# A change to a kernel

A Trainium2 kernel in Tile. Each change is traced through the code before it is run; then its result is given, and at the end why.

## The inputs

From the reference program:

~~~python
D_MODEL = 1024
BATCH = 1
SEQ = 512
DEPTH = 1
HEAD_DIM = 64
D_ATTN = D_MODEL // 2
D_RWKV = D_MODEL - D_ATTN
D_MIX = D_ATTN + D_RWKV
N_ATTN_HEADS = D_ATTN // HEAD_DIM
N_RWKV_HEADS = D_RWKV // HEAD_DIM
DILATED_BRANCHES = ((128, 1), (512, 4), (2048, 16))
Q_BLOCK = 128
LORA_DECAY = 32
LORA_AAA = 32
LORA_MV = 32
LORA_GATE = 96
D_FF = 4 * D_MODEL
NORM_EPS = 1e-6
GN_EPS = 64e-5
N_SHIFT = 3 * D_RWKV + LORA_DECAY + LORA_AAA + LORA_GATE
N_COLS_FIRST = 3 * D_ATTN + N_SHIFT
N_COLS_REST = N_COLS_FIRST + LORA_MV
N_ATTN_HEADS_2 = 8
ATTN_WIDTH = N_ATTN_HEADS_2 * HEAD_DIM
POOL_WIDTH = D_MODEL - ATTN_WIDTH
POOL_WINDOWS = (2, 4, 8, 16)
N_POOL_GROUPS = len(POOL_WINDOWS)
POOL_GROUP = POOL_WIDTH // N_POOL_GROUPS
IN_WIDTH = 3 * ATTN_WIDTH + POOL_WIDTH
MOBA_BLOCK = 256
MOBA_TOPK = 3
QUERY_CHUNK = 32
D_FF_2 = 4 * D_MODEL
EPS = 1e-6
_drawn_inputs = setup_inputs
def setup_inputs(seed=0):
    out = dict(first_inputs(seed))
    for name, value in second_inputs(seed + 1).items():
        if name != "x":
            out[name + "_2"] = value
    return out
def setup_inputs(seed=0):
    import zlib
    import numpy as np
    out = dict(_drawn_inputs(seed))
    spreads = {}
    factors = {'decay_up': 4.921,
     'aaa_a0': 3.62,
     'gn_w': 3.133,
     'gn_b': 8.0,
     'norm_mix_2': 7.107,
     'pool_scale_2': 21.851,
     'norm_mlp_2': 19.055,
     'norm_final_2': 7.401}
    for name, (base, spread) in spreads.items():
        noise = np.random.default_rng([zlib.crc32(name.encode()), seed]).standard_normal(out[name].shape)
        drawn = base * np.exp(spread * noise) if base else spread * noise
        out[name] = __import__('jax').numpy.asarray(drawn.astype(out[name].dtype))
    for name, factor in factors.items():
        out[name] = (out[name] * factor).astype(out[name].dtype)
    return out
~~~

## The kernel

This version passes the check below. Parts that the changes do not touch are left out, as marked.

~~~python
import math
from contextlib import ExitStack
import concourse.bass as bass
import concourse.tile as tile
from concourse import mybir
from concourse._compat import with_exitstack
from concourse.masks import make_identity
F32 = mybir.dt.float32
F32R = mybir.dt.float32r
I32 = mybir.dt.int32
AF = mybir.ActivationFunctionType
OP = mybir.AluOpType
AX = mybir.AxisListType
S, D, DA, DFF = 512, 1024, 512, 4096
NT = S // 128
KD = D // 128
H, HD = 8, 64
C = 64
NCH = S // C
DECAY = math.exp(-0.5)
# ... lines 21 to 27 left out
):
    nc = tc.nc
    mm = nc.tensor.matmul
    V, A, G = nc.vector, nc.scalar, nc.gpsimd
    const = ctx.enter_context(tc.tile_pool(name="const", bufs=1))
    sb = ctx.enter_context(tc.tile_pool(name="sb", bufs=1))
    ps = ctx.enter_context(tc.tile_pool(name="ps", bufs=8, space=bass.MemoryType.PSUM))
    ctx.enter_context(tc.manual_schedule())
# ... lines 36 to 42 stand in the diff
        return sb.tile([128, w], F32, tag="small", bufs=10, name=name)
    def pt(shape, name):
        return ps.tile(shape, F32, tag="p", name=name)
# ... lines 46 to 52 stand in the diff
            while live:
                for g in list(live):
                    try:
                        next(g)
                        yield
# ... lines 58 to 73 stand in the diff
    def w_load():
        j = done["load"]
        if j < len(plan):
            src, shape = plan[j]
            r = sb.tile(shape, F32, tag="raw", bufs=RAW, name="raw")
            nc.sync.dma_start(r, src)
            raws[j] = r
            done["load"] += 1
    def w_split():
        j = done["split"]
        if j < len(plan):
            shape = plan[j][1]
            h = sb.tile(shape, F32R, tag="wh", bufs=WB, name="wh")
            l = sb.tile(shape, F32R, tag="wl", bufs=WB, name="wl")
            r = raws.pop(j)
            A.copy(h, r)
            V.tensor_tensor(l, r, h.bitcast(F32), op=OP.subtract)
            parts[j] = (h, l)
            done["split"] += 1
            w_load()
    def w_next():
        i = done["use"]
        while done["load"] < min(len(plan), i + 1):
            w_load()
        while done["split"] < min(len(plan), i + WB):
            w_split()
        done["use"] += 1
        return parts.pop(i)
    def p_cols(w, c0, n=128):
        plan.append((w[:, c0:c0 + n].rearrange("(k p) c -> p k c", p=128), [128, 8, n]))
    def p_rows(w, r0, nr, c0, n):
        plan.append((w[r0:r0 + nr, c0:c0 + n].rearrange("(k p) c -> p k c", p=128), [128, nr // 128, n]))
# ... lines 106 to 110 left out
    for i in range(4, 8):
        p_cols(w1, i * 128)
    for g in range(4):
        p_rows(w1, g * 256, 256, 1024, 512)
    p_cols(w1, 3072)
    p_cols(w1, 3104)
# ... lines 117 to 126 stand in the diff
                for r in range(2):
                    for m in range(NA):
                        p_cols(wu, m * 128)
            for m in range(NA if half == 0 else 0, 16):
                p_cols(wu, half * 2048 + m * 128)
            for c in range(2):
# ... lines 133 to 139 stand in the diff
            p_cols(w2, i * 128)
    for i in range(4, 8):
        p_cols(w2, i * 128)
    for g in range(4):
        p_rows(w2, g * 256, 256, 1024, 512)
    for i in range(4):
# ... lines 146 to 148 left out
    def mm3(o, lh, ll, rh, rl, first, last):
        mm(o, lh, rh, start=first, stop=False)
        mm(o, lh, rl, start=False, stop=False)
        mm(o, ll, rh, start=False, stop=last)
    class Pair:
        def __init__(self, n, name):
            self.h, self.l = [], []
            for _ in range(n // 4):
                self.h.append(b8([128, 4, 512], F32R, name + "h"))
                self.l.append(b8([128, 4, 512], F32R, name + "l"))
        def hi(self, k, a=0, b=512):
            return self.h[k // 4][:, k % 4, a:b]
        def lo(self, k, a=0, b=512):
            return self.l[k // 4][:, k % 4, a:b]
    def rstd_of(ss, w, n, eps):
        v = small(w, "var")
        V.tensor_scalar(v, ss, 1.0 / n, eps, op0=OP.mult, op1=OP.add)
        r = small(w, "rstd")
        G.tensor_tensor(r, v, mhalf[:, :w], op=OP.pow)
        return r
    def transpose_to(src, pair, k0, t, n=4):
        p = pt([128, n, 128], "tp")
        for k in range(n):
            nc.tensor.transpose(p[:, k, :], src[:, k * 128:(k + 1) * 128], ident)
        yield
        q = k0 // 4
        ho = pair.h[q][:, k0 % 4:k0 % 4 + n, t * 128:(t + 1) * 128]
        lo = pair.l[q][:, k0 % 4:k0 % 4 + n, t * 128:(t + 1) * 128]
        A.copy(ho, p)
        yield
        V.tensor_tensor(lo, p, ho.bitcast(F32), op=OP.subtract)
        yield
    def norm_T(src, gain, pair, t):
        h = t4([128, D], "hn")
        ss = small(1, "ss")
        A.activation(h, src, AF.Square, accum_out=ss)
        yield
        r = rstd_of(ss, 1, D, 1e-6)
        yield
        V.scalar_tensor_tensor(h, src, r, gain, op0=OP.mult, op1=OP.mult)
        yield
        for q in range(2):
            yield from transpose_to(h[:, q * 512:(q + 1) * 512], pair, 4 * q, t)
# ... lines 192 to 218 stand in the diff
    make_identity(nc, ident)
# ... lines 220 to 226 stand in the diff
        return prm[:, i:i + 1]
    def delta_to(d):
        G.iota(d, pattern=[[-1, 512]], base=384, channel_multiplier=1, allow_small_or_imprecise_dtypes=True)
    def constants():
        p = pt([128, 128], "pp")
        nc.tensor.transpose(p[:, :NPR], prow, ident[:NPR, :NPR])
        V.tensor_copy(prm, p[:, :NPR])
        V.tensor_scalar(omu, prm[:, PMU:PMU + 14], -1.0, 1.0, op0=OP.mult, op1=OP.add)
        yield
        G.memset(masko, 1.0)
        for hf in range(2):
            rows = masko[hf * 64:hf * 64 + 64]
            G.affine_select(out=rows[:, 0:64], in_=rows[:, 0:64], pattern=[[1, 64]],
# ... lines 240 to 251 stand in the diff
        di = t2([128, 512], "di", I32)
        dm = t2([128, 512], "dm", I32)
        cnt = t2([128, 512], "cnt")
        tmp = t2([128, 512], "tmp")
        V.tensor_copy(di, delta)
        yield
        V.tensor_scalar(cnt, delta, 128.0, None, op0=OP.is_le)
# ... lines 259 to 266 left out
        V.tensor_scalar(m1, cnt, 0.0, BIG, op0=OP.is_equal, op1=OP.mult)
        yield
        for n in (2, 3):
            V.tensor_scalar(tmp, cnt, float(n), -math.log(n), op0=OP.is_equal, op1=OP.mult)
            yield
            V.tensor_add(m1, m1, tmp)
            yield
        V.tensor_scalar(tmp, delta, 0.0, BIG, op0=OP.is_lt, op1=OP.mult)
# ... lines 275 to 286 stand in the diff
        for g in range(4):
            wh, wl = w_next()
            for kk in range(2):
                k = 2 * g + kk
                for t in range(NT):
                    a, b_ = t * 128, (t + 1) * 128
                    mm3(pv[t], pair.hi(k, a, b_), pair.lo(k, a, b_), wh[:, kk], wl[:, kk], k == 0, k == KD - 1)
                    pull(rate)
        for t in range(NT):
            A.copy(dst[:, t, :], pv[t])
    def proj_qk(pair, rate=1):
        q = b8([128, 4, 512], F32, "qT")
        k = b8([128, 4, 512], F32, "kT")
        for a, b in ((0, 256), (256, 512)):
# ... lines 301 to 448 stand in the diff
            i, h = units[u]
            n = (i + 1) * 128
            ft, r0 = h // 2, (h % 2) * 64
            if h == 0:
                den[i], mxs[i] = small(8, "den"), small(8, "max")
            p = pt([128, 512], "sc")
# ... lines 455 to 459 left out
            A.activation(s[:, :n], s[:, :n], AF.Exp, bias=mxs[i][:, h:h + 1], scale=-1.0,
                         accum_out=den[i][:, h:h + 1])
            sc[u] = s
        def trans(u):
            i, h = units[u]
            s = sc.pop(u)
            p = pt([128, 4, 128], "ptp")
            for j in range(i + 1):
                nc.tensor.transpose(p[:, j, :], s[:, j * 128:(j + 1) * 128], ident)
            pT[u] = t2([128, 4, 128], "pT")
            (A.copy if h % 2 else V.tensor_copy)(pT[u][:, :i + 1], p[:, :i + 1])
        def values(u):
            i, h = units[u]
            if h == 0:
                pvs[i] = pt([128, 8, 64], "pv")
            t = pT.pop(u)
            for j in range(i + 1):
                mm(pvs[i][:, h, :], t[:, j, :], vt[:, j, h * 64:h * 64 + 64], start=(j == 0), stop=(j == i))
            if h == H - 1:
                rden = small(8, "rden")
                V.reciprocal(rden, den[i])
                o = t2([128, 8, 64], "ao")
# ... lines 482 to 502 stand in the diff
    def chunk_products():
        for c in range(NCH):
            if c % 2 == 0:
                om.append(b8([128, 16, 128], F32, "om"))
            for par in range(2):
                r0 = par * 64
# ... lines 509 to 517 left out
            for b_ in range(2):
                r0 = rb + 32 * b_
# ... lines 520 to 522 left out
    def inverse():
# ... lines 524 to 535 left out
        for j in range(31):
# ... lines 537 to 539 left out
                            ti[:, j:j + 1, 0:ncol].to_broadcast([128, ni, ncol]), op=OP.mult)
            V.tensor_tensor(ti[:, j + 1:, 0:ncol], ti[:, j + 1:, 0:ncol], o, op=OP.subtract)
            yield
        nc.sync.dma_start(scr_t, ti[0:64])
        V.tensor_scalar(gin, ti.rearrange("p i c -> p c i"), -1.0, None, op0=OP.mult)
        nc.sync.dma_start(scr_q.rearrange("b u s t -> (b u) s t"), gin)
# ... lines 546 to 551 stand in the diff
        for par in range(2):
            G.memset(th[par * 64 + 32:par * 64 + 64, :, 0:32], 0.0)
            for b_ in range(2):
                r0 = par * 64 + b_ * 32
# ... lines 556 to 571 stand in the diff
            for par in range(2):
                q0 = par * 64 + 32
                (A.copy if par else V.tensor_copy)(fs[q0:q0 + 32, e], p[q0:q0 + 32])
# ... lines 575 to 584 stand in the diff
                q0 = par * 64
                V.tensor_scalar(th[q0:q0 + 32].rearrange("p (i e) t -> p i e t", e=2)[:, :, e, 32:64],
                                p[q0:q0 + 32], -1.0, None, op0=OP.mult)
# ... lines 588 to 626 stand in the diff
        def bc(ap):
            return ap[:, :, None].to_broadcast([128, 8, 64])
        bv = t2([128, 4, 2, 64], "bv")
        for ee in range(2):
            r0 = 64 * ee
# ... lines 632 to 639 left out
        V.tensor_reduce(mean, y, axis=AX.X, op=OP.add)
        yield
        V.tensor_scalar(mean, mean, 1.0 / HD, None, op0=OP.mult)
        V.tensor_tensor(y, y, bc(mean), op=OP.subtract)
        yield
        j = t2([128, 8, 64], "ysq")
        A.activation(j, y, AF.Square)
        yield
        var = small(8, "var")
# ... lines 649 to 658 stand in the diff
        yield
        V.tensor_tensor(yf, yf, bvf, op=OP.add)
        yield
# ... lines 662 to 780 stand in the diff
            A.activation(r[:, a:b], p[:, a:b], AF.Relu)
            V.tensor_tensor(r[:, a:b], r[:, a:b], r[:, a:b], op=OP.mult)
            A.copy(f.hi(m, a, b), r[:, a:b])
            V.tensor_tensor(f.lo(m, a, b), r[:, a:b], f.hi(m, a, b).bitcast(F32), op=OP.subtract)
        for half in range(2):
# ... lines 786 to 789 left out
            for m, a, b in jobs:
                if a == 256 or m == NA:
                    drain()
                squares(m, proj_feat(pair, a, b, rate if half == 0 and a == 0 and b == 256 else 1), f, a, b)
            for c in range(2):
                for ts in (((0, 1), (2, 3)) if half and c else ((0, 1, 2, 3),)):
                    po = {t: pt([128, 512], "pd") for t in ts}
                    for g in range(8):
                        wh, wl = w_next()
# ... lines 799 to 804 left out
                    for t in ts:
                        o = acc[t][:, c * 512:c * 512 + 512]
                        if first and half == 0:
                            A.copy(o, po[t])
                        else:
                            V.tensor_tensor(o, po[t], o, op=OP.add)
# ... lines 811 to 824 stand in the diff
    hp = gains["h"]
    qT, kT = proj_qk(hp, 2)
# ... lines 827 to 833 stand in the diff
        delta_to(delta)
        V.tensor_scalar(m1, delta, 0.0, BIG * 100, op0=OP.is_lt, op1=OP.mult)
        yield
        V.tensor_add(m1, delta, m1)
        yield
# ... lines 839 to 842 left out
        G.iota(icnt, pattern=[[1, 16]], base=1, channel_multiplier=0, allow_small_or_imprecise_dtypes=True)
# ... lines 844 to 847 left out
    drain()
    mx = Pair(8, "m")
# ... lines 850 to 865 left out
        V.tensor_tensor(m, m, u, op=OP.subtract)
# ... lines 867 to 871 left out
        A.activation(y, p, AF.Identity, scale=col(PPS + gi))
# ... lines 873 to 877 left out
    for gi in range(3):
        p = proj_feat(hp)
        drain()
        bg(pool(gi, p))
    for _ in attention(qT, kT, vt, lambda h: ams[h // 4][:, h % 4, :], fin2):
        pull(1)
    drain()
    bg(pool(3, proj_feat(hp)))
    drain()
    gl2 = bcast(norm_mlp_2[0], D)
    hp = Pair(8, "h")
    def fin_out2(t, pj):
        for c in range(2):
            sl = slice(c * 512, c * 512 + 512)
            V.tensor_tensor(xx[t][:, sl], pj[c], xx[t][:, sl], op=OP.add)
# ... lines 893 to 899 stand in the diff
        o = t4([128, D], "fin")
        ss = small(1, "ss")
        A.activation(o, xx[t], AF.Square, accum_out=ss)
        yield
        r = rstd_of(ss, 1, D, 1e-6)
# ... lines 905 to 909 left out
    drain()
# ... lines 911 to 915 left out
def kernel(**inputs):
# ... lines 917 to 923 left out
    for name in _INS:
        a = _np.ascontiguousarray(inputs[name])
        arrays[f"in_{name}_dram"] = a
        args.append(nc.dram_tensor(f"in_{name}_dram", a.shape, _mybir.dt.from_np(a.dtype), kind="ExternalInput").ap())
    for i, (shape, dtype) in enumerate(_OUTS):
        dt = _mybir.dt.from_np(_np.dtype(dtype))
        args.append(nc.dram_tensor(f"out_{i}_dram", shape, dt, kind="ExternalOutput").ap())
# ... lines 931 to 935 left out
~~~

## The check

Each version is built for the chip and then run in the instruction-level simulator with its race detector on. The run must end, and the outputs must be finite and agree with the reference within bounds. A version can fail by a data race, a semaphore race, a deadlock, NaN or inf, wrong values, a read of memory that it has not written, or a refusal by the build. The simulator fills memory that was never written with NaN and refuses most reads of bytes that still belong to an earlier tile. Tile gives a tile its slot at its first write; tiles of one tag take their slots in the order in which the code first writes them, while other ready work may be reordered; a deadlock over slots is found when the kernel is built.

## Change 1, to the kernel above

~~~diff
--- before.py
+++ after.py
@@ -36,7 +36,7 @@
     def b8(shape, dt, name):
         return sb.tile(shape, dt, tag="b8", bufs=16, name=name)
     def t2(shape, name, dt=F32):
-        return sb.tile(shape, dt, tag="t2", bufs=10, name=name)
+        return sb.tile(shape, dt, tag="t2", bufs=12, name=name)
     def t4(shape, name):
         return sb.tile(shape, F32, tag="t4", bufs=2, name=name)
     def small(w, name):
@@ -46,7 +46,8 @@
     def dump(name, ap):
         if dbg is not None and name in dbg:
             nc.sync.dma_start(dbg[name], ap)
-    queue = []
+    queue, side = [], []
+    owed = [0.0]
     def bg(*gens):
         def turns():
             live = list(gens)
@@ -58,16 +59,25 @@
                     except StopIteration:
                         live.remove(g)
         queue.append(turns())
-    def pull(n=1):
-        while n > 0 and queue:
+    def step(q):
+        while q:
             try:
-                next(queue[0])
-                n -= 1
+                next(q[0])
+                return True
             except StopIteration:
-                queue.pop(0)
+                q.pop(0)
+        return False
+    def pull(n=1, other=0.0):
+        for _ in range(n):
+            if not step(queue):
+                break
+        owed[0] += other
+        while owed[0] >= 1.0:
+            owed[0] -= 1.0
+            step(side)
     def drain(left=0):
         while len(queue) > left:
-            pull(1)
+            step(queue)
     RAW, WB = 3, 2
     plan, raws, parts = [], {}, {}
     done = {"load": 0, "split": 0, "use": 0}
@@ -117,10 +127,11 @@
     for ft in range(4):
         for i in (1, 0, 2):
             p_cols(w1, 1536 + i * 512 + ft * 128)
-    def plan_out(w):
-        for r in range(2):
-            for k in range(KD):
-                p_rows(w, k * 128, 128, 0, 1024)
+    def plan_out(w, ks=(range(KD),)):
+        for kk in ks:
+            for r in range(2):
+                for k in kk:
+                    p_rows(w, k * 128, 128, 0, 1024)
     def plan_ffn(wu, wd):
         for half in range(2):
             if half == 0:
@@ -133,7 +144,7 @@
                 for r in range(2 if half and c else 1):
                     for g in range(8):
                         p_rows(wd, half * 2048 + g * 256, 256, c * 512, 512)
-    plan_out(w_out[0])
+    plan_out(w_out[0], (range(0, 4), range(4, 8)))
     plan_ffn(w_ffn_up[0], w_ffn_down[0])
     for r in range(2):
         for i in range(NA):
@@ -192,27 +203,29 @@
     def bcast(src, n, dst=None, name="gb"):
         if dst is None:
             dst = sb.tile([128, n], F32, tag="gb", bufs=2, name=name)
-        nc.scalar.dma_start(dst, src.partition_broadcast(128))
+        nc.sync.dma_start(dst, src.partition_broadcast(128))
         return dst
     hp = Pair(8, "h")
     xres = [b8([128, 2, 1024], F32, "xres") for _ in range(2)]
     xx = [xres[t // 2][:, t % 2] for t in range(NT)]
-    for t in range(NT):
+    def load_x(t):
         nc.sync.dma_start(xx[t], x[0, t * 128:(t + 1) * 128, :])
+    load_x(0)
+    load_x(1)
     g1 = bcast(norm_mix_pre[0], D)
-    for _ in range(RAW):
-        w_load()
+    w_load()
+    load_x(2)
+    load_x(3)
+    w_load()
+    w_load()
     PW0, PA0, PKK, PKA, PRK, PMU, PML, PPS, NPR = 0, 4, 8, 12, 16, 20, 32, 34, 38
     prow = t2([NPR, 128], "prow")
     for r, src in ((PW0, decay_w0), (PA0, aaa_a0), (PKK, k_k), (PKA, k_a), (PPS, pool_scale_2)):
-        nc.scalar.dma_start(prow[r:r + 4], src[0].rearrange("(a b) -> a b", b=128))
-    nc.scalar.dma_start(prow[PRK:PRK + 4], r_k[0].rearrange("(a c) b -> a (c b)", c=2))
-    nc.scalar.dma_start(prow[PMU:PMU + 12], mu_shift[0, 0:1536].rearrange("(a b) -> a b", b=128))
-    nc.scalar.dma_start(prow[PML:PML + 1], mu_shift[0:1, 1536:1664])
-    nc.scalar.dma_start(prow[PML + 1:PML + 2], mu_shift[0:1, 1568:1696])
-    gup = const.tile([128, 512], F32, name="gup")
-    G.memset(gup[0:32], 0.0)
-    nc.scalar.dma_start(gup[32:128], gate_up[0])
+        nc.sync.dma_start(prow[r:r + 4], src[0].rearrange("(a b) -> a b", b=128))
+    nc.sync.dma_start(prow[PRK:PRK + 4], r_k[0].rearrange("(a c) b -> a (c b)", c=2))
+    nc.sync.dma_start(prow[PMU:PMU + 12], mu_shift[0, 0:1536].rearrange("(a b) -> a b", b=128))
+    nc.sync.dma_start(prow[PML:PML + 1], mu_shift[0:1, 1536:1664])
+    nc.sync.dma_start(prow[PML + 1:PML + 2], mu_shift[0:1, 1568:1696])
     mhalf = const.tile([128, 8], F32, name="mhalf")
     G.memset(mhalf, -0.5)
     ident = const.tile([128, 128], F32, name="ident")
@@ -220,7 +233,6 @@
     prm = const.tile([128, NPR], F32, name="prm")
     omu = const.tile([128, 14], F32, name="omu")
     masko = const.tile([128, 128], F32, name="masko")
-    ind = const.tile([128, 4, 8], F32, name="ind")
     ind2 = const.tile([128, 2], F32, name="ind2")
     m1 = const.tile([128, 512], F32, name="m1")
     def col(i):
@@ -240,12 +252,9 @@
                             compare_op=OP.is_gt, fill=0.0, base=0, channel_multiplier=-1)
             G.affine_select(out=rows[:, 64:128], in_=rows[:, 64:128], pattern=[[1, 64]],
                             compare_op=OP.is_ge, fill=0.0, base=0, channel_multiplier=-1)
-        G.memset(ind, 0.0)
         G.memset(ind2, 0.0)
         for par in range(2):
             G.memset(ind2[par * 64:par * 64 + 64, par:par + 1], 1.0)
-            for ft in range(4):
-                G.memset(ind[par * 64:par * 64 + 64, ft, par * 4 + ft:par * 4 + ft + 1], 1.0)
         yield
         delta = t2([128, 512], "delta")
         delta_to(delta)
@@ -275,12 +284,12 @@
         yield
         V.tensor_add(m1, m1, tmp)
         yield
-    def proj_feat(pair, a=0, b=512, rate=1):
+    def proj_feat(pair, a=0, b=512, rate=1, other=0.0):
         wh, wl = w_next()
         p = pt([128, 512], "pj")
         for k in range(KD):
             mm3(p[:, a:b], wh[:, k], wl[:, k], pair.hi(k, a, b), pair.lo(k, a, b), k == 0, k == KD - 1)
-            pull(rate)
+            pull(rate, other)
         return p
     def proj_tok(pair, dst, rate=1):
         pv = [pt([128, 512], "pv") for _ in range(NT)]
@@ -301,148 +310,24 @@
             for i in range(4):
                 p = proj_feat(pair, a, b, rate)
                 A.activation(q[:, i, a:b], p[:, a:b], AF.Copy, scale=-0.125)
+            drain()
         for i in range(4):
             A.copy(k[:, i, :], proj_feat(pair, rate=rate))
         return q, k
     g01 = [norm_T(xx[t], g1, hp, t) for t in range(NT)]
+    next(g01[0])
+    next(g01[1])
+    w_split()
+    w_split()
     bg(g01[0], g01[1])
     drain()
     bg(g01[2], g01[3])
+    qT, kT = proj_qk(hp, 2)
     bg(constants())
-    qT, kT = proj_qk(hp)
     vt = b8([128, 4, 512], F32, "vt")
     proj_tok(hp, vt)
-    dump("h", hp.h[0].bitcast(F32))
     drain()
-    ups = t4([32, 2, 512], "ups")
-    nc.scalar.dma_start(ups[:, 0], decay_up[0])
-    nc.scalar.dma_start(ups[:, 1], aaa_up[0])
-    scanm = t2([128, 512], "scanm")
-    G.memset(scanm, 1.0)
-    G.memset(scanm.rearrange("p (c t) -> p c t", t=C)[:, :, 0:1], 0.0)
-    sxg = const.tile([128, 512], F32, name="sxg")
-    bk = [b8([128, 2, 1024], F32, "bk") for _ in range(2)]
-    xr = [b8([128, 2, 8, 2, 64], F32, "xr") for _ in range(2)]
-    uv = [b8([128, 4, 2, 4, 64], F32, "uv") for _ in range(2)]
-    bkt = [b8([128, 4, 4, 128], F32, "bkt") for _ in range(2)]
-    pcs = const.tile([128, 4, 8], F32, name="pcs")
-    bss = const.tile([128, 4, 8], F32, name="bss")
-    for q in range(2):
-        for c in range(4):
-            r0 = 64 if c % 2 == 0 else 0
-            G.memset(uv[q][r0:r0 + 64, c], 0.0)
-    def ch(ap):
-        return ap.rearrange("p (c t) -> p c t", t=C)
-    def shift(p, i, name):
-        s = t2([128, 512], "sh")
-        G.memset(s[:, 0:1], 0.0)
-        A.activation(s[:, 1:512], p[:, 0:511], AF.Identity, scale=col(PMU + i))
-        V.scalar_tensor_tensor(s, p, omu[:, i:i + 1], s, op0=OP.mult, op1=OP.add)
-        return s
-    tw = shift(proj_feat(hp), 12, "tw")
-    A.activation(tw[0:32], tw[0:32], AF.Tanh)
-    ag = shift(proj_feat(hp), 13, "ag")
-    A.activation(sxg, ag, AF.Sigmoid)
-    def lora():
-        for ft in range(4):
-            b = bk[ft // 2][:, ft % 2]
-            p = pt([128, 512], "lw")
-            mm(p, ups[:, 0, ft * 128:(ft + 1) * 128], tw[0:32], start=True, stop=True)
-            yield
-            sg = t2([128, 512], "sg")
-            A.activation(sg, p, AF.Sigmoid, bias=col(PW0 + ft))
-            yield
-            p = pt([128, 512], "la")
-            mm(p, ups[:, 1, ft * 128:(ft + 1) * 128], ag[0:32], start=True, stop=True)
-            V.tensor_tensor_scan(b[:, 512:1024], scanm, sg, 0.0, op0=OP.mult, op1=OP.add)
-            yield
-            A.activation(b[:, 0:512], p, AF.Sigmoid, bias=col(PA0 + ft))
-            yield
-    n2p = bsp = None
-    n2s = None
-    def heads(ft, k, r, v):
-        nonlocal n2p, bsp, n2s
-        if ft == 0:
-            n2p = pt([8, 512], "n2p")
-            bsp = pt([128, 4, 8], "bsp")
-        b = bk[ft // 2][:, ft % 2]
-        xa = xr[ft // 2][:, ft % 2]
-        P = t2([128, 512], "P")
-        A.activation(P, b[:, 512:1024], AF.Exp, scale=-DECAY)
-        yield
-        sq = t2([128, 512], "sq")
-        A.activation(sq, k, AF.Square, scale=col(PKK + ft))
-        p = pt([128, 4, 128], "vt")
-        for t in range(NT):
-            nc.tensor.transpose(p[:, t, :], v[:, t * 128:(t + 1) * 128], ident)
-        yield
-        Pi = t2([128, 512], "Pi")
-        A.activation(Pi, b[:, 512:1024], AF.Exp, scale=DECAY)
-        G.tensor_copy(pcs[:, ft, :], ch(P)[:, :, C - 1])
-        yield
-        for q in range(2):
-            for e in range(2):
-                r0 = 64 * e
-                A.copy(uv[q][r0:r0 + 64, e::2, :, ft, :],
-                       p[r0:r0 + 64, 2 * q:2 * q + 2].rearrange("p t (a v) -> p t a v", a=2))
-            yield
-        km = t2([128, 512], "km")
-        V.tensor_scalar(km, b[:, 0:512], 1.0, col(PKA + ft), op0=OP.subtract, op1=OP.mult)
-        yield
-        V.scalar_tensor_tensor(km, km, 1.0, k, op0=OP.add, op1=OP.mult)
-        mm(n2p, ind[:, ft], sq, start=(ft == 0), stop=(ft == 3))
-        yield
-        aP = t2([128, 512], "aP")
-        G.tensor_tensor(aP, b[:, 0:512], Pi, op=OP.mult)
-        rk = t2([128, 512], "rk")
-        V.scalar_tensor_tensor(rk, r, col(PRK + ft), km, op0=OP.mult, op1=OP.mult)
-        yield
-        bb = b.rearrange("p (c s t) -> p c s t", s=4, t=C)
-        V.tensor_tensor(bb[:, :, 0::3], km.rearrange("p (c s t) -> p c s t", s=2, t=C),
-                        Pi.rearrange("p (c s t) -> p c s t", s=2, t=C), op=OP.mult)
-        yield
-        V.scalar_tensor_tensor(b.rearrange("p (c s) -> p c s", s=256)[:, :, 64:192],
-                               k.rearrange("p (c s) -> p c s", s=128), col(PKK + ft),
-                               aP.rearrange("p (c s) -> p c s", s=128), op0=OP.mult, op1=OP.mult)
-        for t in range(NT):
-            mm(bsp[:, t, 2 * ft:2 * ft + 2], rk[:, t * 128:(t + 1) * 128], ind2, start=True, stop=True)
-        yield
-        bp = t4([128, 8, 128], "bp")
-        G.tensor_tensor(bp, b.rearrange("p (c s) -> p c s", s=128),
-                        pcs[:, ft, :, None].to_broadcast([128, 8, 128]), op=OP.mult)
-        V.scalar_tensor_tensor(xa[:, :, 0, 1:C], ch(k)[:, :, 1:C], col(PKK + ft), ch(P)[:, :, 0:C - 1],
-                               op0=OP.mult, op1=OP.mult)
-        yield
-        V.tensor_scalar(xa[:, :, 0, 0:1], ch(k)[:, :, 0:1], col(PKK + ft), None, op0=OP.mult)
-        V.tensor_tensor(xa[:, :, 1, :], ch(r), ch(P), op=OP.mult)
-        if ft == 3:
-            n2s = t2([8, 512], "n2s")
-            V.tensor_scalar(n2s, n2p, 1e-24, None, op0=OP.max)
-            for b_ in range(2):
-                nc.sync.dma_start(scr_n[b_].rearrange("h c s -> h c s"),
-                                  n2s.rearrange("h (c b s) -> h c b s", b=2, s=32)[:, :, b_])
-            V.tensor_copy(bss, bsp)
-        yield
-        yield
-        yield
-        for q in range(2):
-            p = pt([128, 4, 128], "bt")
-            for c in range(4):
-                nc.tensor.transpose(p[:, c, :], bp[:, 4 * q + c, :], ident)
-            yield
-            A.copy(bkt[q][:, :, ft, :], p)
-            yield
-    scr_n = nc.dram_tensor("scr_n", (2, 8, 8, 32), F32, kind="Internal").ap()
-    scr_g = nc.dram_tensor("scr_g", (2, 64, 32, 32), F32, kind="Internal").ap()
-    scr_t = nc.dram_tensor("scr_t", (64, 32, 32), F32, kind="Internal").ap()
-    scr_q = nc.dram_tensor("scr_q", (2, 64, 32, 32), F32, kind="Internal").ap()
-    bg(lora())
-    for ft in range(4):
-        z = {}
-        for i, nm in ((1, "k"), (0, "r"), (2, "v")):
-            z[nm] = shift(proj_feat(hp), i * 4 + ft, nm)
-        bg(heads(ft, z["k"], z["r"], z["v"]))
-    def attention(qT, kT, vt, mask, finish):
+    def attention(qT, kT, vt, mask, finish, last=32, lag=(2, 3)):
         units = [(i, h) for i in range(NT) for h in range(H)]
         sc, pT, pvs, den, mxs = {}, {}, {}, {}, {}
         def scores(u):
@@ -482,21 +367,165 @@
                 V.tensor_tensor(o, pvs.pop(i), rden[:, :, None].to_broadcast([128, 8, 64]), op=OP.mult)
                 return finish(i, o.rearrange("p h v -> p (h v)"))
         fin = None
-        for u in range(len(units) + 3):
+        for u in range(len(units) + lag[1]):
             if u < len(units):
                 scores(u)
-            if 2 <= u < len(units) + 2:
-                trans(u - 2)
-            for _ in range(3):
-                if fin is not None:
-                    fin = None if next(fin, 0) == 0 else fin
-            if 3 <= u:
-                f = values(u - 3)
+                yield
+            if lag[0] <= u < len(units) + lag[0]:
+                trans(u - lag[0])
+                yield
+            if fin is not None:
+                fin = None if next(fin, 0) == 0 else fin
+            if lag[1] <= u:
+                f = values(u - lag[1])
                 fin = f if f is not None else fin
-            yield
+                yield
         while fin is not None:
             fin = None if next(fin, 0) == 0 else fin
             yield
+    ag1 = sb.tile([128, 512], F32, tag="gb", bufs=2, name="ag1")
+    bcast(attn_out_gain[0], 512, dst=ag1)
+    def fin1(i, o):
+        ss = small(1, "ss")
+        j = t2([128, 512], "junk")
+        A.activation(j, o, AF.Square, accum_out=ss)
+        yield 1
+        r = rstd_of(ss, 1, 512, 1e-6)
+        yield 1
+        V.scalar_tensor_tensor(o, o, r, ag1, op0=OP.mult, op1=OP.mult)
+        dump("at%d" % i, o)
+        yield 1
+        p = pt([128, 4, 128], "tp")
+        for k in range(4):
+            nc.tensor.transpose(p[:, k, :], o[:, k * 128:(k + 1) * 128], ident)
+        yield 1
+        A.copy(qT[:, :, i * 128:(i + 1) * 128], p)
+        yield 1
+    def fin2(i, o):
+        for _ in transpose_to(o, mx, 0, i):
+            yield 1
+    side.append(attention(qT, kT, vt, lambda h: m1, fin1))
+    ups = t4([32, 2, 512], "ups")
+    nc.sync.dma_start(ups[:, 0], decay_up[0])
+    nc.sync.dma_start(ups[:, 1], aaa_up[0])
+    scanm = t2([128, 512], "scanm")
+    G.memset(scanm, 1.0)
+    G.memset(scanm.rearrange("p (c t) -> p c t", t=C)[:, :, 0:1], 0.0)
+    sxg = const.tile([128, 512], F32, name="sxg")
+    bk = [b8([128, 2, 1024], F32, "bk") for _ in range(2)]
+    xr = [b8([128, 2, 8, 2, 64], F32, "xr") for _ in range(2)]
+    uv = [b8([128, 4, 2, 4, 64], F32, "uv") for _ in range(2)]
+    bkt = [b8([128, 4, 4, 128], F32, "bkt") for _ in range(2)]
+    pcs = const.tile([128, 4, 8], F32, name="pcs")
+    bss = const.tile([128, 4, 8], F32, name="bss")
+    for q in range(2):
+        for c in range(4):
+            r0 = 64 if c % 2 == 0 else 0
+            G.memset(uv[q][r0:r0 + 64, c], 0.0)
+    def ch(ap):
+        return ap.rearrange("p (c t) -> p c t", t=C)
+    def shift(p, i, name):
+        s = t2([128, 512], "sh")
+        G.memset(s[:, 0:1], 0.0)
+        A.activation(s[:, 1:512], p[:, 0:511], AF.Identity, scale=col(PMU + i))
+        V.scalar_tensor_tensor(s, p, omu[:, i:i + 1], s, op0=OP.mult, op1=OP.add)
+        return s
+    SIDE = 0.55
+    tw = shift(proj_feat(hp, other=SIDE), 12, "tw")
+    A.activation(tw[0:32], tw[0:32], AF.Tanh)
+    ag = shift(proj_feat(hp, other=SIDE), 13, "ag")
+    A.activation(sxg, ag, AF.Sigmoid)
+    def lora():
+        for ft in range(4):
+            b = bk[ft // 2][:, ft % 2]
+            p = pt([128, 512], "lw")
+            mm(p, ups[:, 0, ft * 128:(ft + 1) * 128], tw[0:32], start=True, stop=True)
+            yield
+            sg = t2([128, 512], "sg")
+            A.activation(sg, p, AF.Sigmoid, bias=col(PW0 + ft))
+            yield
+            p = pt([128, 512], "la")
+            mm(p, ups[:, 1, ft * 128:(ft + 1) * 128], ag[0:32], start=True, stop=True)
+            V.tensor_tensor_scan(b[:, 512:1024], scanm, sg, 0.0, op0=OP.mult, op1=OP.add)
+            yield
+            A.activation(b[:, 0:512], p, AF.Sigmoid, bias=col(PA0 + ft))
+            yield
+    def heads(ft, k, r, v):
+        b = bk[ft // 2][:, ft % 2]
+        xa = xr[ft // 2][:, ft % 2]
+        hd = b8([128, 4, 512], F32, "hd")
+        P, Pi, km, aP = (hd[:, i] for i in range(4))
+        A.activation(P, b[:, 512:1024], AF.Exp, scale=-DECAY)
+        yield
+        sq = t2([128, 512], "sq")
+        A.activation(sq, k, AF.Square, scale=col(PKK + ft))
+        p = pt([128, 4, 128], "vt")
+        for t in range(NT):
+            nc.tensor.transpose(p[:, t, :], v[:, t * 128:(t + 1) * 128], ident)
+        yield
+        A.activation(Pi, b[:, 512:1024], AF.Exp, scale=DECAY)
+        G.tensor_copy(pcs[:, ft, :], ch(P)[:, :, C - 1])
+        yield
+        V.tensor_scalar(km, b[:, 0:512], 1.0, col(PKA + ft), op0=OP.subtract, op1=OP.mult)
+        yield
+        G.tensor_tensor(aP, b[:, 0:512], Pi, op=OP.mult)
+        V.scalar_tensor_tensor(km, km, 1.0, k, op0=OP.add, op1=OP.mult)
+        yield
+        for q in range(2):
+            for e in range(2):
+                r0 = 64 * e
+                A.copy(uv[q][r0:r0 + 64, e::2, :, ft, :],
+                       p[r0:r0 + 64, 2 * q:2 * q + 2].rearrange("p t (a v) -> p t a v", a=2))
+            yield
+        bb = b.rearrange("p (c s t) -> p c s t", s=4, t=C)
+        V.tensor_tensor(bb[:, :, 0::3], km.rearrange("p (c s t) -> p c s t", s=2, t=C),
+                        Pi.rearrange("p (c s t) -> p c s t", s=2, t=C), op=OP.mult)
+        p = pt([2, 512], "n2p")
+        mm(p, ind2, sq, start=True, stop=True)
+        yield
+        V.scalar_tensor_tensor(b.rearrange("p (c s) -> p c s", s=256)[:, :, 64:192],
+                               k.rearrange("p (c s) -> p c s", s=128), col(PKK + ft),
+                               aP.rearrange("p (c s) -> p c s", s=128), op0=OP.mult, op1=OP.mult)
+        yield
+        bp = t4([128, 8, 128], "bp")
+        G.tensor_tensor(bp, b.rearrange("p (c s) -> p c s", s=128),
+                        pcs[:, ft, :, None].to_broadcast([128, 8, 128]), op=OP.mult)
+        rk = sq
+        V.scalar_tensor_tensor(rk, r, col(PRK + ft), km, op0=OP.mult, op1=OP.mult)
+        yield
+        n2s = aP
+        V.tensor_scalar(n2s[0:2], p, 1e-24, None, op0=OP.max)
+        for b_ in range(2):
+            nc.sync.dma_start(scr_n[b_, ft::4], n2s[0:2].rearrange("h (c b s) -> h c b s", b=2, s=32)[:, :, b_])
+        yield
+        V.scalar_tensor_tensor(xa[:, :, 0, 1:C], ch(k)[:, :, 1:C], col(PKK + ft), ch(P)[:, :, 0:C - 1],
+                               op0=OP.mult, op1=OP.mult)
+        V.tensor_scalar(xa[:, :, 0, 0:1], ch(k)[:, :, 0:1], col(PKK + ft), None, op0=OP.mult)
+        p = pt([128, 4, 2], "bsp")
+        for t in range(NT):
+            mm(p[:, t, :], rk[:, t * 128:(t + 1) * 128], ind2, start=True, stop=True)
+        yield
+        V.tensor_tensor(xa[:, :, 1, :], ch(r), ch(P), op=OP.mult)
+        yield
+        V.tensor_copy(bss[:, :, 2 * ft:2 * ft + 2], p)
+        yield
+        for q in range(2):
+            p = pt([128, 4, 128], "bt")
+            for c in range(4):
+                nc.tensor.transpose(p[:, c, :], bp[:, 4 * q + c, :], ident)
+            yield
+            A.copy(bkt[q][:, :, ft, :], p)
+            yield
+    scr_n = nc.dram_tensor("scr_n", (2, 8, 8, 32), F32, kind="Internal").ap()
+    scr_g = nc.dram_tensor("scr_g", (2, 64, 32, 32), F32, kind="Internal").ap()
+    scr_t = nc.dram_tensor("scr_t", (64, 32, 32), F32, kind="Internal").ap()
+    scr_q = nc.dram_tensor("scr_q", (2, 64, 32, 32), F32, kind="Internal").ap()
+    bg(lora())
+    for ft in range(4):
+        z = {}
+        for i, nm in ((1, "k"), (0, "r"), (2, "v")):
+            z[nm] = shift(proj_feat(hp, other=SIDE), i * 4 + ft, nm)
+        bg(heads(ft, z["k"], z["r"], z["v"]))
     om = []
     def unit(ft, par, c):
         return om[c // 2][:, (c % 2) * 8 + par * 4 + ft, :]
@@ -546,6 +575,7 @@
         yield
         th = b8([128, 32, 64], F32, "th")
         t11 = t4([128, 32, 32], "t11")
+        t11s.append(t11)
         for e in range(2):
             r0 = 64 * (1 - e)
             nc.sync.dma_start(t11[r0:r0 + 32], scr_t[e::2].rearrange("u i c -> i u c"))
@@ -556,16 +586,15 @@
                 nc.sync.dma_start(th[r0:r0 + 32, :, b_ * 32:b_ * 32 + 32],
                                   scr_q[b_, par * 32:par * 32 + 32].rearrange("u s t -> s u t"))
         yield
-        yield
-        yield
-        yield
+    def inverse2():
         fs = t4([128, 2, 16, 32], "fs")
+        t11 = t11s[0]
         for e in range(2):
             r0 = 64 * (1 - e)
             p = pt([128, 16, 32], "f")
-            for par in range(2):
-                for ft in range(4):
-                    for cp in range(4):
+            for ft in range(4):
+                for cp in range(4):
+                    for par in range(2):
                         mm(p[par * 64 + 32:par * 64 + 64, ft * 4 + cp, :],
                            unit(ft, par, 2 * cp + e)[r0:r0 + 32, 32:64],
                            t11[r0:r0 + 32, par * 16 + ft * 4 + cp, :], start=True, stop=True)
@@ -575,10 +604,10 @@
             yield
         for e in range(2):
             p = pt([128, 16, 32], "f2")
-            for par in range(2):
-                q0 = par * 64 + 32
-                for ft in range(4):
-                    for cp in range(4):
+            for ft in range(4):
+                for cp in range(4):
+                    for par in range(2):
+                        q0 = par * 64 + 32
                         mm(p[par * 64:par * 64 + 32, ft * 4 + cp, :], fs[q0:q0 + 32, e, ft * 4 + cp, :],
                            th[q0:q0 + 32, ft * 8 + 2 * cp + e, 32:64], start=True, stop=True)
             for par in range(2):
@@ -588,39 +617,57 @@
             yield
         dump("th", th)
     th = None
+    t11s = []
+    while side and queue:
+        pull(2, 1.0)
+    bg(chunk_products())
+    while side and queue:
+        pull(1, 1.5)
+    while step(side):
+        pull(1)
+    drain()
     mx = Pair(4, "m")
-    ag1 = sb.tile([128, 512], F32, tag="gb", bufs=2, name="ag1")
-    bcast(attn_out_gain[0], 512, dst=ag1)
+    def split_attn():
+        for t in range(NT):
+            sl = slice(t * 128, (t + 1) * 128)
+            A.copy(mx.h[0][:, :, sl], qT[:, :, sl])
+            V.tensor_tensor(mx.l[0][:, :, sl], qT[:, :, sl], mx.h[0][:, :, sl].bitcast(F32), op=OP.subtract)
+            yield
+    accs = [b8([128, 2, 1024], F32, "acc") for _ in range(2)]
+    acc = [accs[t // 2][:, t % 2] for t in range(NT)]
+    for _ in split_attn():
+        pass
+    bg(inverse())
+    def out_proj(pair, ks, finish, rates=(2, 4), left=0):
+        for r in range(2):
+            ts = (2 * r, 2 * r + 1)
+            pj = {t: [pt([128, 512], "po") for _ in range(2)] for t in ts}
+            for k in ks:
+                wh, wl = w_next()
+                for t in ts:
+                    a, b_ = t * 128, (t + 1) * 128
+                    for c in range(2):
+                        sl = slice(c * 512, c * 512 + 512)
+                        mm3(pj[t][c], pair.hi(k, a, b_), pair.lo(k, a, b_), wh[:, 0, sl], wl[:, 0, sl],
+                            k == ks[0], k == ks[-1])
+                        pull(rates[r])
+            if finish is None:
+                for t in ts:
+                    for c in range(2):
+                        A.copy(acc[t][:, c * 512:c * 512 + 512], pj[t][c])
+            else:
+                drain()
+                bg(*[finish(t, pj[t]) for t in ts])
+    out_proj(mx, range(4), None, (1, 2))
+    drain()
+    for _ in inverse2():
+        pass
     gw = sb.tile([128, 2, 512], F32, tag="gb", bufs=2, name="gnwb")
     bcast(gn_w[0], 512, dst=gw[:, 0])
     bcast(gn_b[0], 512, dst=gw[:, 1])
-    def fin1(i, o):
-        ss = small(1, "ss")
-        j = t2([128, 512], "junk")
-        A.activation(j, o, AF.Square, accum_out=ss)
-        yield 1
-        r = rstd_of(ss, 1, 512, 1e-6)
-        yield 1
-        V.scalar_tensor_tensor(o, o, r, ag1, op0=OP.mult, op1=OP.mult)
-        dump("at%d" % i, o)
-        yield 1
-        for _ in transpose_to(o, mx, 0, i):
-            yield 1
-    def fin2(i, o):
-        for _ in transpose_to(o, mx, 0, i):
-            yield 1
-    def seq(*fs):
-        for f in fs:
-            yield from f()
-    bg(seq(chunk_products, inverse))
-    nu = 0
-    for _ in attention(qT, kT, vt, lambda h: m1, fin1):
-        pull(4 if nu < 6 else 3)
-        nu += 1
-    drain()
-    mr = Pair(4, "r")
-    mx.h += mr.h
-    mx.l += mr.l
+    gup = t2([128, 512], "gup")
+    G.memset(gup[0:32], 0.0)
+    nc.sync.dma_start(gup[32:128], gate_up[0])
     def group_norm(t, yt):
         y = yt.rearrange("p f a v -> p (f a) v")
         yf = yt.rearrange("p f a v -> p (f a v)")
@@ -649,10 +696,10 @@
         V.tensor_reduce(var, j, axis=AX.X, op=OP.add)
         yield
         rs = rstd_of(var, 8, HD, 64e-5)
-        yield
         p = pt([128, 512], "gate")
         mm(p, sxg[:, t * 128:(t + 1) * 128], gup, start=True, stop=True)
         yield
+        yield
         V.tensor_tensor(y, y, bc(rs), op=OP.mult)
         yield
         V.tensor_tensor(yf, yf, gw[:, 0], op=OP.mult)
@@ -662,119 +709,109 @@
         V.tensor_tensor(yf, yf, p, op=OP.mult)
         dump("rw%d" % t, yf)
         yield
+        if t == 0:
+            mr = Pair(4, "r")
+            mx.h += mr.h
+            mx.l += mr.l
         yield from transpose_to(yf, mx, 4, t)
-    st = None
-    yt = None
-    PARS = (0, 1)
+    st = yt = None
     gp = {}
+    def rows(par):
+        return slice(par * 64, par * 64 + 64)
     def keys_values(c):
-        for par in PARS:
-            gp[c, par] = pt([128, 4, 64], "gp")
-            for ft in range(4):
-                mm(gp[c, par][par * 64:par * 64 + 64, ft], unit(ft, par, c)[:, 0:64],
-                   uv[c // 4][:, c % 4, par, ft, :], start=(ft == 0), stop=(c == 0), skip_group_check=True)
+        gp[c] = pt([128, 4, 64], "gp")
+        for ft in range(4):
+            for par in range(2):
+                mm(gp[c][rows(par), ft], unit(ft, par, c)[:, 0:64], uv[c // 4][:, c % 4, par, ft, :],
+                   start=(ft == 0), stop=(c == 0), skip_group_check=True)
     keys_values(0)
     for c in range(NCH):
         q, cc, e = c // 4, c % 4, c % 2
         bh = 64 * (1 - e)
-        sn = None
-        for par in PARS:
-            r = slice(par * 64, par * 64 + 64)
-            g = gp.pop((c, par))
-            if c:
-                for ft in range(4):
+        g = gp.pop(c)
+        if c:
+            for ft in range(4):
+                for par in range(2):
+                    r = rows(par)
                     mm(g[r, ft], xr[ft // 2][r, ft % 2, c, 0, :], st[r, ft], start=False, stop=True,
                        skip_group_check=True)
-            if par == 0:
-                gs = sb.tile([128, 4, 64], F32, tag="gs", bufs=1, name="gs")
-            A.copy(gs[r], g[r])
+        gs = sb.tile([128, 4, 64], F32, tag="gs", bufs=1, name="gs")
+        A.copy(gs, g)
+        if c and c + 1 < NCH:
+            sps = sb.tile([128, 4, 64], F32, tag="sps", bufs=1, name="sps")
+            G.tensor_tensor(sps, st, pcs[:, :, c:c + 1].to_broadcast([128, 4, 64]), op=OP.mult)
+        if c + 1 < NCH:
+            keys_values(c + 1)
         pull(2)
-        for par in PARS:
-            r = slice(par * 64, par * 64 + 64)
-            if c and c + 1 < NCH:
-                if par == 0:
-                    sps = sb.tile([128, 4, 64], F32, tag="sps", bufs=1, name="sps")
-                G.tensor_tensor(sps[r], st[r], pcs[r, :, c:c + 1].to_broadcast([64, 4, 64]), op=OP.mult)
-        for par in PARS:
-            r = slice(par * 64, par * 64 + 64)
+        for par in range(2):
+            r = rows(par)
             up = pt([128, 4, 64], "up")
             for ft in range(4):
                 mm(up[bh:bh + 64, ft], th[r, ft * 8 + c, :], gs[r, ft], start=True, stop=True)
-            V.tensor_copy(uv[q][bh:bh + 64, cc, par], up[bh:bh + 64])
+            (A.copy if par else V.tensor_copy)(uv[q][bh:bh + 64, cc, par], up[bh:bh + 64])
+        yp = pt([128, 4, 64], "yp")
+        if c:
+            for ft in range(4):
+                for par in range(2):
+                    r = rows(par)
+                    mm(yp[r, ft], xr[ft // 2][r, ft % 2, c, 1, :], st[r, ft], start=(ft == 0), stop=False,
+                       skip_group_check=True)
+        pull(1)
         if c + 1 < NCH:
-            keys_values(c + 1)
-            for par in PARS:
-                r = slice(par * 64, par * 64 + 64)
-                sp = pt([128, 4, 64], "sp")
-                for ft in range(4):
+            sp = pt([128, 4, 64], "sp")
+            for ft in range(4):
+                for par in range(2):
+                    r = rows(par)
                     mm(sp[r, ft], bkt[q][:, cc, ft, r], uv[q][:, cc, par, ft, :], start=True, stop=True)
-                if par == 0:
-                    sn = sb.tile([128, 4, 64], F32, tag="st", bufs=2, name="st")
-                if c:
-                    V.tensor_tensor(sn[r], sp[r], sps[r], op=OP.add)
-                else:
-                    V.tensor_copy(sn[r], sp[r])
+            st = sb.tile([128, 4, 64], F32, tag="st", bufs=2, name="st")
+            if c:
+                V.tensor_tensor(st, sp, sps, op=OP.add)
+            else:
+                V.tensor_copy(st, sp)
+        for ft in range(4):
+            for par in range(2):
+                mm(yp[rows(par), ft], unit(ft, par, c)[:, 64:128], uv[q][:, cc, par, ft, :],
+                   start=(ft == 0 and c == 0), stop=True, skip_group_check=True)
         if e == 0:
             yt = t2([128, 4, 2, 64], "yt")
-        for par in PARS:
-            r = slice(par * 64, par * 64 + 64)
-            yp = pt([128, 4, 64], "yp")
-            for ft in range(4):
-                mm(yp[r, ft], unit(ft, par, c)[:, 64:128], uv[q][:, cc, par, ft, :], start=True, stop=(c == 0))
-                if c:
-                    mm(yp[r, ft], xr[ft // 2][r, ft % 2, c, 1, :], st[r, ft], start=False, stop=True)
-            A.copy(yt[e * 64:e * 64 + 64, :, par], yp[r])
-        if c + 1 < NCH:
-            st = sn
-        pull(6)
+        for par in range(2):
+            A.copy(yt[e * 64:e * 64 + 64, :, par], yp[rows(par)])
+        pull(5)
         if e == 1:
             dump("y%d" % (c // 2), yt)
             bg(group_norm(c // 2, yt))
-    def out_proj(pair, finish, rates=(2, 4)):
-        for r in range(2):
-            ts = (2 * r, 2 * r + 1)
-            pj = {t: [pt([128, 512], "po") for _ in range(2)] for t in ts}
-            for k in range(KD):
-                wh, wl = w_next()
-                for t in ts:
-                    a, b_ = t * 128, (t + 1) * 128
-                    for c in range(2):
-                        sl = slice(c * 512, c * 512 + 512)
-                        mm3(pj[t][c], pair.hi(k, a, b_), pair.lo(k, a, b_), wh[:, 0, sl], wl[:, 0, sl],
-                            k == 0, k == KD - 1)
-                    pull(rates[r])
-            drain()
-            bg(*[finish(t, pj[t]) for t in ts])
-    def add_normed(t, parts, gain):
-        ss = small(2, "ss2")
+    def add_normed(t, src, gain):
+        ss = small(1, "ss")
         j = t4([128, D], "junk")
-        for c in range(2):
-            A.activation(j[:, c * 512:c * 512 + 512], parts[c], AF.Square, accum_out=ss[:, c:c + 1])
-            yield
-        v = small(1, "s1")
-        V.tensor_tensor(v, ss[:, 0:1], ss[:, 1:2], op=OP.add)
-        r = rstd_of(v, 1, D, 1e-6)
+        A.activation(j, src, AF.Square, accum_out=ss)
+        yield
+        r = rstd_of(ss, 1, D, 1e-6)
         yield
         for c in range(2):
             sl = slice(c * 512, c * 512 + 512)
-            V.scalar_tensor_tensor(j[:, sl], parts[c], r, gain[:, sl], op0=OP.mult, op1=OP.mult)
+            V.scalar_tensor_tensor(j[:, sl], src[:, sl], r, gain[:, sl], op0=OP.mult, op1=OP.mult)
             yield
             V.tensor_tensor(xx[t][:, sl], xx[t][:, sl], j[:, sl], op=OP.add)
             yield
     xres = [b8([128, 2, 1024], F32, "xres") for _ in range(2)]
     xx = [xres[t // 2][:, t % 2] for t in range(NT)]
     for t in range(NT):
-        nc.sync.dma_start(xx[t], x[0, t * 128:(t + 1) * 128, :])
+        load_x(t)
     gpost = bcast(norm_mix_post[0], D)
     hp = Pair(8, "h")
     gains = {}
     def fin_out1(t, pj):
         if t == 0:
             gains["f"] = bcast(norm_ffn_pre[0], D)
-        yield from add_normed(t, pj, gpost)
+        for c in range(2):
+            sl = slice(c * 512, c * 512 + 512)
+            V.tensor_tensor(acc[t][:, sl], pj[c], acc[t][:, sl], op=OP.add)
+            yield
+        yield from add_normed(t, acc[t], gpost)
         dump("x1_%d" % t, xx[t])
         yield from norm_T(xx[t], gains["f"], hp, t)
-    out_proj(mx, fin_out1)
+    drain(1)
+    out_proj(mx, range(4, 8), fin_out1)
     def ffn(pair, acc, first, finish, rate=2):
         def squares(m, p, f, a, b):
             r = t2([128, 512], "relu")
@@ -811,14 +848,12 @@
                     if half and c:
                         drain()
                         bg(*[finish(t) for t in ts])
-    accs = [b8([128, 2, 1024], F32, "acc") for _ in range(2)]
-    acc = [accs[t // 2][:, t % 2] for t in range(NT)]
     def fin_ffn1(t):
         if t == 0:
             gains["h"] = Pair(8, "h")
             gains["p"] = bcast(norm_ffn_post[0], D)
             gains["m"] = bcast(norm_mix_2[0], D)
-        yield from add_normed(t, [acc[t][:, 0:512], acc[t][:, 512:1024]], gains["p"])
+        yield from add_normed(t, acc[t], gains["p"])
         dump("x2_%d" % t, xx[t])
         yield from norm_T(xx[t], gains["m"], gains["h"], t)
     ffn(hp, acc, True, fin_ffn1)
@@ -827,7 +862,7 @@
     vt = b8([128, 4, 512], F32, "vt")
     drain()
     ams = [b8([128, 4, 512], F32, "am") for _ in range(2)]
-    wp = const.tile([128, 4, 128], F32, name="wp")
+    wp = t2([128, 4, 128], "wp")
     icnt = const.tile([128, 16], F32, name="icnt")
     def masks2():
         delta = t2([128, 512], "delta")
@@ -893,7 +928,7 @@
             yield
         dump("x3_%d" % t, xx[t])
         yield from norm_T(xx[t], gl2, hp, t)
-    out_proj(mx, fin_out2)
+    out_proj(mx, range(KD), fin_out2)
     def fin_ffn2(t):
         if t == 0:
             gains["e"] = bcast(norm_final_2, D)
~~~

### Trace

1. The diff in order.
- `t2` goes from 10 to 12 slots. `queue` gains `side`, `owed` and `step`, and `pull` gains `other`.
- `plan_out` takes `ks`. The first use is split into k 0..3 and k 4..7.
- Startup DMAs move to `nc.sync`, const `gup` and `ind` go, and two `w_split` calls are made early.
- `proj_qk` drains after each column half, and `constants` is queued later.
- Attention 1 runs in `side` beside the feature projections, and `fin1` writes its result into `qT`.
- `heads` uses one `b8` tile `hd`, a `[2,512]` norm product and a small `bsp` per ft.
- `inverse` is split in two, `accs` comes earlier, and `out_proj` runs in two k ranges.
- The scan puts both `par` halves into one PSUM tile. `mr` is made inside `group_norm`, and `wp` becomes `t2`.

2. Space. `t2` adds 2 x 2048 = 4096 bytes. `gup` (2048), const `wp` (2048) and `ind` (128) leave, 4224 in all. The total falls by 128 bytes.

3. Weight order. At start there are three loads, then `w_split` twice; each split pops a raw tile before `w_load` takes another, so three raw slots suffice. The first `w_next` finds split = 2 and pops part 0. `out_proj(mx, range(4), None, ...)` consumes k 0..3 for r = 0 and again for r = 1, then `range(4, 8)` does likewise. `plan_out(w_out[0], (range(0, 4), range(4, 8)))` lists exactly that. The second layer uses the default, r over all eight k, and calls `range(KD)`. Orders agree.

4. Does `proj_qk` read columns 256..511 of `hp` too early? Generators 2 and 3 are queued, and the first column half reads only 0..255. `drain()` then finishes them before a = 256. `constants()` is drained before attention or `shift` can use `m1`, `prm` and `omu`.

5. `b8`, 16 slots. Once `xres` is dead: `hp` 4, `qT`, `kT`, `vt` 3, `bk`, `xr`, `uv`, `bkt` 8, making 15, and `hd` is the sixteenth. `heads` generators run one after another, and each `hd` is read last by code before the next one's first write. At `chunk_products`, `hp` has gone: 3 + 8 + 4 `om` = 15. During the inverse `bk`, `kT`, `vt` and `qT` die.

6. Is there room for `mr`? Live in the scan: `xr`, `uv`, `bkt` 6, `om` 4, `th` 1, `mx` 2, `accs` 2 = 15, and `mr` wants 2. But `group_norm(0)` is queued only after c = 1, whose `yp` matmul is the last read of `om[0]`. So 14 + 2 = 16, and the slot wait points backwards in program order.

7. `t2`, 12 slots. Around the eighth lora step: `tw`, `ag`, `scanm`, `sg`, `k` = 5, plus attention scores 3 and `pT` 1 = 9. At the sixteenth step the lora reads are done before `r` is written. For `heads(0)`: `k`, `r`, `v`, `sq` = 4, while `v` is read out at its second step; the next `k` comes after 8 pulls and the next `r` after 16, when `k` and `r` of ft = 0 have been read. Attention adds about 6 with `ao` and `junk`. This stays below 12. The pool and score allocations are partly left out, so the second layer cannot be counted; `wp` adds one tile and the tag has two more.

8. `t4`, 2 slots: `ups` and one `bp` in the first stage. `t11` lives from `inverse` into `inverse2`, where `fs` is the second. `gb`, 2 slots: `g1` with `ag1`, then `gw`, then `gpost`. `gains["f"]` needs `gw` dead; `out_proj` drains `group_norm(3)` before it queues `fin_out1`.

9. `heads` data. `P`, `Pi`, `km` and `aP` read `b` before `bb` overwrites it. `rk = sq` is written after `mm(p, ind2, sq)`, and `n2s = aP` after the read of `aP`. Are the norms still in the right heads? Formerly the row was `par * 4 + ft`; `scr_n[b_, ft::4]` with two rows gives ft and ft + 4. `p` is rebound only after the last use of each product. `bss[:, :, 2 * ft:2 * ft + 2]` receives `[128,4,2]`.

10. Does `fin1` overwrite queries still needed? It writes columns of block i after `values` of unit (i, 7), whose scores are long issued; later scores belong to block i+1. The score lines are left out, but `n = (i + 1) * 128` shows the block layout. Each `fin` needs six calls, and eight units pass before the next, so none is replaced unfinished. `while step(side): pull(1)` finishes it before `split_attn`.

11. Scan PSUM bits. `keys_values` has `start=(ft == 0)` for par 0 and par 1, in different quadrants. Per the Trainium skill's PSUM page, that clears a bank only on the quadrants written, so ft 1..3 overwrite on clear bits. For c = 3, `xr` x `st` adds onto set bits. `yp` at c = 0 starts at ft = 0 in the second loop. At c = 1..7 the `st` loop starts and the `unit` loop adds. `st` is rebound after `yp` has read it; at c = 7 it is the one made at c = 6.

12. Two row tiles now write one bank: `g[r, ft]` and `yp[r, ft]` have K rows 0..63 and 64..127. Is that a bank conflict? The PSUM page reports collisions measured for one bank x quadrant; these outputs lie in disjoint quadrants. Its quoted vendor text is stricter, whole bank. The earlier `f2` product already issued row tiles at 32 and 96 into one bank back to back at the change of `par`, and that version passes. `up`, whose two halves share quadrants, keeps a tile per `par`.

13. PSUM slots. Stage one: `pj`, one `heads` product, `pv`, score or transpose, `tp`, about 5. Second `out_proj`, r = 1: four new `po` beside four old = 8. The first pull of 4 reads all four old ones, before any `tp`.

14. `drain(1)` leaves `group_norm(3)`. r = 0 reads token blocks 0 and 1 only; `drain()` precedes r = 1, so block 3 is written. `acc` is written for all four t by the first `out_proj`. `load_x` sees the rebound `xx`. `gup` rows 0..31 are memset and 32..127 loaded before the gate matmul.

15. No fault follows from the printed lines. The riskiest access is the pair of row tiles in one bank, closed by disjoint quadrants; next is the `mr` slot count, closed by `om[0]` dying at c = 1. The forecast is a pass.

Verdict before the run: it passes the check (chance of passing: 80 in 100).

### Result

The version passed the check.

## Why change 1 passed

A near version deadlocked:

~~~text
DeadlockException: Deadlock detected!
Tile hn_124 (needed by I-126, InstActivation from kernel.py::195) is waiting for a slot of tag 't4' of pool 'sb' (bufs=2); all of that tag's slots are held by hn_106, hn_109.
Tile raw_238 (needed by I-239, InstDMACopy from kernel.py::89) is waiting for a slot of tag 'raw' (without tag= or offset=, a tile's tag is its name) of pool 'sb' (bufs=3); all of that tag's slots are held by raw_116, raw_122, raw_82.
If the tiles on a line above must be live at the same time, raise bufs= for their tag or give some of them another tag.
  line 968, in kernel: with _tile.TileContext(nc) as tc:
~~~

From that version to this one:

~~~diff
--- before.py
+++ after.py
@@ -321,6 +321,4 @@
     w_split()
     bg(g01[0], g01[1])
-    next(g01[2])
-    next(g01[3])
     drain()
     bg(g01[2], g01[3])
~~~

The easiest place to break is the early start of the norms. `norm_T` takes `h = t4([128, D], "hn")` and writes it with the `Square` activation before its first yield, and tag `t4` has `bufs=2`. The change adds `next(g01[0])` and `next(g01[1])`, which fill both slots. Their transposes, the last readers, are issued only by the `drain()` after `bg(g01[0], g01[1])`. That `drain()` stands before `bg(g01[2], g01[3])`, so the third and fourth `hn` are first written behind those reads.

The near version also calls `next(g01[2])` and `next(g01[3])` before that `drain()`. The message shows the result: `hn_124`, wanted by an `InstActivation`, waits while `hn_106` and `hn_109` hold the tag. These are likely the tiles of `g01[2]`, `g01[0]` and `g01[1]`. The transposes that would free a slot come later in the code, and they wait for the `var` tiles, whose first writes the order within tag `small` puts behind the `ss` tile that the stuck activation also first writes. The `raw` line likely follows from it: the third loaded tile, `raw_82`, is freed only by a later split, whose `A.copy` is behind the stuck activation.

The deciding rule comes from code and message: with `manual_schedule()`, a tile's first write must not stand ahead of the last reads of the tiles holding its tag's slots when those reads, or something they wait for, must come behind the instruction with that write, by its engine's order or by the order in which a tag's tiles are first written.

The trace in hindsight. The forecast was right, but no step tested the place that the near version breaks. Step 8 counts `t4` from "`ups` and one `bp` in the first stage" and leaves out the `hn` tiles; step 3 checks only `raw` around the early splits.

Step 5 is false in "During the inverse `bk`, `kT`, `vt` and `qT` die": attention is finished by `while step(side)`, and `split_attn`, the last reader of `qT`, runs whole before `bg(inverse())`, so at least `kT`, `vt` and `qT` are dead before it.

Steps 7 and 10 leaned on left-out lines for `t2` and the score operands; the result settles both for the checker. Step 12's row tiles in one bank are settled for the simulator only; on a chip this is not run.

To carry over. When generators are advanced early under a manual schedule, count the tiles each one first writes before its first yield against that tag's `bufs`, and check that the last reads of the earlier tiles are issued before the next first write.
